# A change to a kernel

A Trainium2 kernel in Tile for eight cores. Each change is traced through the code before it is run; then its result is given, and at the end why.

## The inputs

From the reference program:

~~~python
D_MODEL = 1024
BATCH = 1
SEQ = 2048
DEPTH = 1
CHUNK = 64
GROUP_W = 512
N_GROUPS = 3
D_MIX = N_GROUPS * GROUP_W
H_A = 4
DH_A = GROUP_W // H_A
CONV_K = 4
POOL_WINDOWS = (2, 4, 8, 16)
N_POOL = len(POOL_WINDOWS)
DC_B = GROUP_W // N_POOL
H_C = 4
DH_C = GROUP_W // H_C
N_MEM = 256
EPS = 1e-6
_SIZES = (2 * GROUP_W, GROUP_W, GROUP_W, GROUP_W, 2 * H_A, GROUP_W, GROUP_W, GROUP_W, GROUP_W)
N_IN = sum(_SIZES)
_OFFS = tuple(int(v) for v in np.cumsum(_SIZES)[:-1])
kernel_name = "hybrid_mlstm_pool_memattn_block"
_drawn_inputs = setup_float32
def setup_float32(seed: int = 0) -> dict:
    key = jax.random.key(0)
    ks = jax.random.split(key, 16)
    nrm = jax.random.normal
    f32 = jnp.float32
    x = nrm(ks[0], (BATCH, SEQ, D_MODEL), f32)
    mem = nrm(ks[1], (BATCH, N_MEM, D_MODEL), f32)
    norm_g = 1.0 + 0.1 * nrm(ks[2], (DEPTH, D_MODEL), f32)
    w_in = nrm(ks[3], (DEPTH, D_MODEL, N_IN), f32) * D_MODEL ** -0.5
    b_i = 0.1 * nrm(ks[4], (DEPTH, H_A), f32)
    b_f = jnp.linspace(3.0, 6.0, H_A, dtype=f32)[None, :] + 0.1 * nrm(ks[5], (DEPTH, H_A), f32)
    b_gates = jnp.concatenate([b_i, b_f], axis=-1)
    conv_w = nrm(ks[6], (DEPTH, CONV_K, 2 * GROUP_W), f32) * CONV_K ** -0.5
    conv_b = 0.02 * nrm(ks[7], (DEPTH, 2 * GROUP_W), f32)
    mlstm_norm_g = 1.0 + 0.1 * nrm(ks[8], (DEPTH, GROUP_W), f32)
    pool_w = nrm(ks[9], (DEPTH, N_POOL, DC_B, DC_B), f32) * DC_B ** -0.5
    pool_scale = 1.0 + 0.1 * nrm(ks[10], (DEPTH, GROUP_W), f32)
    mem_norm_g = 1.0 + 0.1 * nrm(ks[11], (DEPTH, D_MODEL), f32)
    w_mem_kv = nrm(ks[12], (DEPTH, D_MODEL, 2 * GROUP_W), f32) * D_MODEL ** -0.5
    w_out = nrm(ks[13], (DEPTH, D_MIX, D_MODEL), f32) * D_MIX ** -0.5
    final_norm_g = 1.0 + 0.1 * nrm(ks[14], (D_MODEL,), f32)
    return {"x": x, "mem": mem, "norm_g": norm_g, "w_in": w_in, "b_gates": b_gates,
            "conv_w": conv_w, "conv_b": conv_b, "mlstm_norm_g": mlstm_norm_g,
            "pool_w": pool_w, "pool_scale": pool_scale, "mem_norm_g": mem_norm_g,
            "w_mem_kv": w_mem_kv, "w_out": w_out, "final_norm_g": final_norm_g}
def setup_float32(seed=0):
    import zlib
    import numpy as np
    out = dict(_drawn_inputs(seed))
    spreads = {}
    factors = {'conv_b': 24.902, 'mem_norm_g': 8.0, 'mlstm_norm_g': 4.166, 'pool_scale': 4.37}
    for name, (base, spread) in spreads.items():
        noise = np.random.default_rng([zlib.crc32(name.encode()), seed]).standard_normal(out[name].shape)
        drawn = base * np.exp(spread * noise) if base else spread * noise
        out[name] = __import__('jax').numpy.asarray(drawn.astype(out[name].dtype))
    for name, factor in factors.items():
        out[name] = (out[name] * factor).astype(out[name].dtype)
    return out
def setup_inputs():
    return {k: jnp.asarray(v).astype(jnp.bfloat16) for k, v in setup_float32(0).items()}
~~~

## The kernel

This version passes the check below. Parts that the changes do not touch are left out, as marked.

~~~python
import numpy as np
import concourse.bass as bass
from concourse import mybir
from concourse.libnrt import (
    PhysicalAddress,
    get_dma_mask_from_physical,
    logical_to_physical_core_id,
)
BF = mybir.dt.bfloat16
F32 = mybir.dt.float32
ALU = mybir.AluOpType
ACT = mybir.ActivationFunctionType
AX = mybir.AxisListType
HALO = 16
NT = 256
NX = NT + HALO
NQ = NT + 3
EPS = 1e-6
QC = 0.25 / float(np.sqrt(128.0))
NEG = -1.0e30
O_Q, O_K, O_V, O_O, O_ZA, O_G, O_U, O_ZB, O_QC, O_ZC = 0, 512, 1024, 1536, 2048, 2560, 2568, 3080, 3592, 4104
WINS = (2, 4, 8, 16)
def input_shard_spec():
    return {"w_mem_kv": (None, None, ("core_a", "core_b", "hbm"))}
def rank_table():
    t = np.zeros((8, 128, 96), np.float32)
    for r in range(8):
# ... lines 28 to 33 left out
        for g, w in enumerate(WINS):
# ... lines 35 to 37 left out
def kernel(tc, ins, outs):
    nc = tc.nc
    out = outs[0]
    P = 128
    x2 = ins["x"][0]
    w_in = ins["w_in"][0].rearrange("(ko p) n -> p ko n", p=P)
    w_out = ins["w_out"][0].rearrange("(ko p) n -> p ko n", p=P)
    wkv_d = ins["w_mem_kv"][0].rearrange("(ko p) n -> p ko n", p=P)
    table = nc.inline_tensor(rank_table(), name="ranktab")
    spid = nc.sync.partition_id()
    apid = nc.scalar.partition_id()
    E = mybir.EngineType
    with (
        tc.sbuf_pool(name="cst", bufs=1) as cp,
        tc.sbuf_pool(name="wts", bufs=1) as wp,
        tc.sbuf_pool(name="wk", bufs=2) as wk,
        tc.psum_pool(name="pj", bufs=5) as pj,
        tc.psum_pool(name="tp", bufs=3) as tp,
        tc.tile_pool(name="dr", bufs=1, space=bass.MemoryType.DRAM) as dr,
# ... lines 57 to 68 stand in the diff
        x_h = x2.rearrange("(t p) d -> p t d", p=HALO)
        nc.sync.dma_start(out=xm[:, 0:1, :], in_=x_t[:, bass.ds(spid * 2, 1), :])
        nc.sync.dma_start(out=xm[:, 1:2, :], in_=x_t[:, bass.ds(spid * 2 + 1, 1), :])
        nc.sync.dma_start(out=xh[:], in_=x_h[:, bass.ds((spid * 16 + 127) % 128, 1), :])
# ... lines 73 to 79 stand in the diff
        def wload(name, lo, after=None):
            t = wp.tile([P, 8, 512], BF, name=name, tag="w", bufs=NW)
            d = nc.sync.dma_start(out=t[:], in_=w_in[:, :, lo : lo + 512])
            if after is not None:
                tc.add_manual_dep(d.ins, after.ins.name, mybir.DependencyInfo(mybir.DependencyClass.Sync, mybir.DependencyReason.DATA), reason="pace")
            return t
        NW = 5
        w_v = wload("w_v", O_V)
        w_k = wload("w_k", O_K)
        memt = cp.tile([P, 2, 1024], BF, name="memt", tag="memres")
        nc.sync.dma_start(out=memt[:], in_=ins["mem"][0].rearrange("(t p) d -> p t d", p=P))
# ... lines 91 to 105 stand in the diff
        nc.gpsimd.memset(v1[:, :, :, 128:129], 1.0)
        ones8 = cp.tile([4, 8], F32, name="ones8")
        nc.vector.memset(ones8[:], 1.0)
        phi = cp.tile([4, 9], F32, name="phi")
        nc.vector.memset(phi[:, 0:1], 0.0)
        fold = cp.tile([P, P], F32, name="fold")
        for i in range(2):
            nc.gpsimd.tensor_tensor(out=fold[:, 64 * i : 64 * i + 64], in0=idf[:, 0:64], in1=idf[:, 64:128], op=ALU.add)
        def rs_act(rs, ssq):
            nc.scalar.activation(out=rs, in_=ssq, func=ACT.Ln, scale=1.0 / 1024, bias=epst[0 : ssq.shape[0], :])
            nc.scalar.activation(out=rs, in_=rs, func=ACT.Exp, scale=-0.5)
        xT = cp.tile([P, 8, NX], BF, name="xT")
        ssx = cp.tile([P, 3], F32, name="ssx")
        rsx = cp.tile([P, 3], F32, name="rsx")
        junka = wk.tile([P, 1024], BF, name="junka", tag="junka", bufs=1)
        junkd = wk.tile([P, 1024], BF, name="junkd", tag="xsh", bufs=1)
        nc.scalar.activation(out=junka[:], in_=xm[:, 0, :], func=ACT.Square, accum_out=ssx[:, 0:1])
        rs_act(rsx[:, 0:1], ssx[:, 0:1])
        nc.vector.scalar_tensor_tensor(out=junkd[:], in0=xm[:, 1, :], scalar=1.0, in1=xm[:, 1, :], op0=ALU.mult, op1=ALU.mult, accum_out=ssx[:, 1:2])
        rs_act(rsx[:, 1:2], ssx[:, 1:2])
        nc.scalar.activation(out=junka[0:HALO, :], in_=xh[:], func=ACT.Square, accum_out=ssx[0:HALO, 2:3])
        rs_act(rsx[0:HALO, 2:3], ssx[0:HALO, 2:3])
# ... lines 128 to 138 stand in the diff
        xs1 = wk.tile([P, 1024], BF, name="xs", tag="xs", bufs=2)
        nc.vector.tensor_scalar(out=xs1[:], in0=xm[:, 1, :], scalar1=rsx[:, 1:2], scalar2=None, op0=ALU.mult)
        xsh = wk.tile([HALO, 1024], BF, name="xsh", tag="xsh", bufs=1)
        nc.vector.tensor_scalar(out=xsh[:], in0=xh[:], scalar1=rsx[0:HALO, 2:3], scalar2=rt[0:HALO, 0:1], op0=ALU.mult, op1=ALU.mult)
        def put_T(xs, np_, col):
            ps = tp.tile([P, 8, np_], BF, name="tpx", tag="tp")
            for k in range(8):
                nc.tensor.transpose(out=ps[:, k, :], in_=xs[0:np_, k * P : (k + 1) * P], identity=idb[0:np_, 0:np_])
            nd = 5 if np_ == P else 8
            nc.vector.tensor_tensor(out=xT[:, 0:nd, col : col + np_], in0=ps[:, 0:nd, :], in1=gcol[:, 0:nd].unsqueeze(2).to_broadcast([P, nd, np_]), op=ALU.mult)
            for k in range(nd, 8):
                nc.scalar.activation(out=xT[:, k, col : col + np_], in_=ps[:, k, :], func=ACT.Copy, scale=gcol[:, k : k + 1])
# ... lines 151 to 166 stand in the diff
                nc.tensor.matmul(ps[:, 0:n], lhsT=w[:, k, lo : lo + P], rhs=xT[:, k, NX - n :], start=(k == 0), stop=(k == 7))
            return ps
        def proj_R(w, t):
            ps = pj.tile([P, 512], F32, name="pjR", tag="pj")
            for k in range(8):
# ... lines 172 to 174 left out
        c_all = cp.tile([P, 8, 516], BF, name="c_all")
        kv_all = cp.tile([P, 8, 256], BF, name="kv_all")
        ev0 = cp.tile([P, 7, 1024], BF, name="ev0")
        ev1 = cp.tile([P, 7, 2, 512], BF, name="ev1")
        with tc.collective(
            replica_groups=[list(range(8))],
            shared_outs=[g_all[:], c_all[:], kv_all[:], ev0[:], ev1[:]],
            sems=3 + 21,
        ) as cc:
# ... lines 184 to 189 left out
            for k in range(8):
                nc.tensor.matmul(gp[0:36, 0:NT], lhsT=wg[:, k, :], rhs=xT[:, k, HALO:], start=(k == 0), stop=(k == 7))
            fa = cp.tile([64, NT], F32, name="fa", tag="faemr")
            fm_ = cp.tile([64, NT], F32, name="fm_")
            f_ = slice(32, 36)
            nc.scalar.activation(out=fa[f_, :], in_=gp[f_, 0:NT], func=ACT.Abs, bias=bg[f_, :])
# ... lines 196 to 201 stand in the diff
            nc.vector.scalar_tensor_tensor(out=ar[:], in0=gp[0:4, 0:NT], scalar=bg[0:4, :], in1=Fc[:], op0=ALU.add, op1=ALU.subtract)
            Am = cp.tile([4, NT], F32, name="Am")
            nc.vector.tensor_tensor_scan(out=Am[:], data0=ar[:], data1=ar[:], initial=NEG, op0=ALU.max, op1=ALU.max)
            gsend = cp.tile([4, 2], F32, name="gsend")
            nc.vector.tensor_copy(out=gsend[:, 0:1], in_=Fc[:, NT - 1 : NT])
            gs_i = nc.vector.tensor_copy(out=gsend[:, 1:2], in_=Am[:, NT - 1 : NT])
            nam = cp.tile([4, 1], F32, name="nam")
            nc.vector.tensor_scalar(out=nam[:], in0=Am[:, NT - 1 : NT], scalar1=-1.0, scalar2=None, op0=ALU.mult)
# ... lines 210 to 220 left out
            def conv_a(w, dst, h, blk):
                ps = proj_T(w, h * P, NQ)
                ac = wk.tile([P, NT], F32, name="cacc", tag="cacc", bufs=3)
                nc.scalar.activation(out=ac[:], in_=ps[:, 0:NT], func=ACT.Identity, scale=cols[:, C_CW + blk : C_CW + blk + 1], bias=cols[:, C_CB + blk : C_CB + blk + 1])
                for j in range(1, 4):
                    nc.vector.scalar_tensor_tensor(out=ac[:], in0=ps[:, j : j + NT], scalar=cols[:, C_CW + 8 * j + blk : C_CW + 8 * j + blk + 1], in1=ac[:], op0=ALU.mult, op1=ALU.add)
                pend.append((dst, h, blk, ac))
            def conv_t():
                dst, h, blk, ac = pend.pop(0)
                th = wk.tile([P, NT], F32, name="cth", tag="cth", bufs=3)
                nc.scalar.activation(out=th[:], in_=ac[:], func=ACT.Tanh, scale=(0.5 / QC if blk < 4 else 0.5))
                pend2.append((dst, h, th, ac))
            def conv_f():
                dst, h, th, ac = pend2.pop(0)
# ... lines 235 to 252 stand in the diff
            for t in range(2):
                xs = wk.tile([P, 1024], BF, name="xs", tag="xs", bufs=2)
                nc.gpsimd.tensor_scalar(out=xs[:], in0=memt[:, t, :], scalar1=mrs[:, t : t + 1], scalar2=None, op0=ALU.mult)
                mxs.append(xs)
            conv_a(w_k, kT, 3, 7)
            conv_t()
            conv_f()
            cps = tp.tile([P, 32], F32, name="cps", tag="tp")
            for t in range(2):
                nc.tensor.transpose(out=cps[:, t * 4 : t * 4 + 4], in_=ar[:, t * P : (t + 1) * P], identity=idf[0:4, 0:4])
                nc.tensor.transpose(out=cps[:, 8 + t * 4 : 12 + t * 4], in_=wr[:, t * P : (t + 1) * P], identity=idf[0:4, 0:4])
            acol = cp.tile([P, 2, 4], F32, name="acol")
            wcol = cp.tile([P, 2, 4], F32, name="wcol")
            nc.vector.tensor_copy(out=acol[:], in_=cps[:, 0:8].rearrange("p (t h) -> p t h", t=2))
            nc.vector.tensor_copy(out=wcol[:], in_=cps[:, 8:16].rearrange("p (t h) -> p t h", t=2))
            conv_t()
# ... lines 269 to 275 stand in the diff
                nc.scalar.activation(out=u[:], in_=ps[:, 0:NX], func=ACT.Copy)
                cur, lo, w = u, 0, 1
                while w < WINS[g]:
                    nxt = wk.tile([P, NX], F32, name=f"s{w}", tag=("sA" if w in (1, 4) else "sB"), bufs=1)
                    n = NX - lo - w
                    nc.gpsimd.tensor_tensor(out=nxt[:, lo + w : NX], in0=cur[:, lo + w : NX], in1=cur[:, lo : lo + n], op=ALU.add)
# ... lines 282 to 292 stand in the diff
                    nc.tensor.transpose(out=ps[:, k, :], in_=mxs[t][:, k * P : (k + 1) * P], identity=idb[:])
                nc.scalar.activation(out=memT[:, :, t * P : (t + 1) * P], in_=ps[:], func=ACT.Copy)
            kr = cp.tile([P, 2, 4, 128], BF, name="kr", tag="krqe")
            def kr_block(h):
                ps = tp.tile([P, 2, P], BF, name="tpk", tag="tp")
                for t in range(2):
                    nc.tensor.transpose(out=ps[:, t, :], in_=kT[:, h, t * P : (t + 1) * P], identity=idb[:])
                for t in range(2):
                    nc.vector.tensor_scalar(out=kr[:, t, h, :], in0=ps[:, t, :], scalar1=wcol[:, t, h : h + 1], scalar2=None, op0=ALU.mult)
            u_block(0)
            kr_block(0)
# ... lines 304 to 310 stand in the diff
            cl = cp.tile([P, 516], BF, name="cl")
            for h in range(4):
                ps = pj.tile([P, 512], F32, name="pjc", tag="pj")
                for t in range(2):
                    nc.tensor.matmul(ps[:, 0:129], lhsT=kr[:, t, h, :], rhs=v1[:, t, h, :], start=(t == 0), stop=(t == 1))
                nc.scalar.activation(out=cl[:, h * 129 : (h + 1) * 129], in_=ps[:, 0:129], func=ACT.Copy)
            mp = pj.tile([P, 512], F32, name="pjm", tag="pj")
            for k in range(8):
# ... lines 319 to 325 stand in the diff
            ps = tp.tile([P, NT], BF, name="tpm2", tag="tp")
            for t in range(2):
                nc.tensor.transpose(out=ps[:, t * P : (t + 1) * P], in_=tmpT[:, t * P : (t + 1) * P], identity=idb[:])
            tmpR = cp.tile([P, NT], BF, name="tmpR")
            nc.vector.tensor_scalar(out=tmpR[:], in0=ps[:], scalar1=rt[:, 18:19], scalar2=None, op0=ALU.mult)
            kvs = cp.tile([P, NT], BF, name="kvs")
            nc.vector.scalar_tensor_tensor(out=kvs[:], in0=tmpT[:], scalar=rt[:, 17:18], in1=tmpR[:], op0=ALU.mult, op1=ALU.add)
# ... lines 333 to 339 stand in the diff
            nc.vector.tensor_tensor(out=gsc[:], in0=gsc[:], in1=rt[0:4, 1:9], op=ALU.add)
            mgx = cp.tile([4, 1], F32, name="mgx")
            nc.vector.tensor_reduce(out=mgx[:], in_=gsc[:], op=ALU.max, axis=AX.X)
            nc.vector.tensor_scalar(out=mgx[:], in0=mgx[:], scalar1=0.0, scalar2=None, op0=ALU.max)
            ftm = cp.tile([4, 8], F32, name="ftm")
            mpv = cp.tile([4, 1], F32, name="mpv")
            nc.vector.tensor_tensor(out=ftm[:], in0=g_all[:, :, 0], in1=rt[0:4, 9:17], op=ALU.mult)
            nc.vector.tensor_reduce(out=mpv[:], in_=ftm[:], op=ALU.add, axis=AX.X)
            nc.vector.tensor_tensor(out=mpv[:], in0=mpv[:], in1=mgx[:], op=ALU.add)
# ... lines 349 to 351 left out
            nc.vector.tensor_scalar(out=rb[:, 0:NT], in0=Am[:], scalar1=mpv[:], scalar2=-1.0, op0=ALU.max, op1=ALU.mult)
            nc.vector.tensor_copy(out=rb[:, 256:257], in_=mpv[:])
            nc.vector.tensor_scalar(out=gsc[:], in0=gsc[:], scalar1=mgx[:], scalar2=None, op0=ALU.subtract)
            nc.scalar.activation(out=rb[:, 257:265], in_=gsc[:], func=ACT.Exp)
            emr = cp.tile([4, NT], F32, name="emr", tag="faemr")
            nc.vector.tensor_tensor(out=emr[:], in0=rb[:, 0:NT], in1=Fc[:], op=ALU.subtract)
            nc.scalar.activation(out=emr[:], in_=emr[:], func=ACT.Exp)
            rbd = dr.tile([4, RB], F32, name="rbd")
# ... lines 360 to 366 stand in the diff
                nc.scalar.activation(out=qcT[:, h, :], in_=ps[:, 0:NT], func=ACT.Copy, scale=float(128.0**-0.5))
            conv_a(w_q, qT, 0, 0)
            qc_block(0)
            conv_a(w_q, qT, 1, 1)
            conv_t()
# ... lines 372 to 384 left out
            nc.sync.dma_start(out=plw[:], in_=ins["pool_w"][0].rearrange("g c d -> c g d"))
            mg = cp.tile([P, 512], BF, name="mg")
            nc.sync.dma_start(out=mg[:], in_=ins["mlstm_norm_g"][0].partition_broadcast(P))
            w_za = wload("w_za", O_ZA)
            w_o = wload("w_o", O_O)
            gf = cp.tile([P, 1024], BF, name="gf")
            nc.sync.dma_start(out=gf[:], in_=ins["final_norm_g"][:].partition_broadcast(P))
# ... lines 392 to 394 left out
            for hf in range(2):
                hs = slice(64 * hf, 64 * hf + 64)
                nc.sync.dma_start(out=gf2[hs, :], in_=ins["final_norm_g"][hf * 512 : hf * 512 + 512].partition_broadcast(64))
                nc.sync.dma_start(out=x2t[hs, :, :], in_=x_q[:, bass.ds(spid * 4 + 2, 2), hf * 512 : hf * 512 + 512])
            wo = []
            for i in range(3):
                t = wp.tile([P, 4, 1024], BF, name=f"wo{i}", tag="w", bufs=NW)
                j = (i + 1) % 3
                nc.sync.dma_start(out=t[:], in_=w_out[:, 4 * j : 4 * j + 4, :])
                wo.append(t)
# ... lines 405 to 407 left out
            def w_block(h):
                nc.scalar.activation(out=WT[:, h, 0:256], in_=bc[:, h, 0:256], func=ACT.Exp, bias=acol[:, 0, h : h + 1])
                nc.scalar.activation(out=WT[:, h, 256:384], in_=bc[:, h, 128:256], func=ACT.Exp, bias=acol[:, 1, h : h + 1])
                for d in range(2):
                    blk = WT[:, h, 256 * d : 256 * d + 128]
                    nc.gpsimd.affine_select(out=blk, in_=blk, pattern=[[1, P]], compare_op=ALU.is_ge, fill=0.0, base=0, channel_multiplier=-1)
            def silu2(dst, ps, n):
                th = wk.tile([P, 512], F32, name="zth", tag="zth", bufs=2)
                nc.scalar.activation(out=th[:, 0:n], in_=ps[:, 0:n], func=ACT.Tanh, scale=0.5)
                nc.vector.scalar_tensor_tensor(out=dst, in0=th[:, 0:n], scalar=1.0, in1=ps[:, 0:n], op0=ALU.add, op1=ALU.mult)
            ycT = cp.tile([P, 4, NT], BF, name="ycT")
            pns, ptss = {}, {}
            def att_s(h):
# ... lines 421 to 427 stand in the diff
                for t in range(2):
                    nc.scalar.activation(out=pn[:, t, :], in_=sp[:, t * 256 : (t + 1) * 256], func=ACT.Exp, bias=nmx[:, t : t + 1], accum_out=sm[:, t : t + 1])
                pns[h] = (pn, sm)
            def att_n(h):
                pn, sm = pns[h]
                nc.vector.reciprocal(out=sm[:], in_=sm[:])
                for t in range(2):
                    nc.vector.tensor_scalar(out=pn[:, t, :], in0=pn[:, t, :], scalar1=sm[:, t : t + 1], scalar2=None, op0=ALU.mult)
            def att_t(h):
                pn, sm = pns[h]
                pt = tp.tile([P, 2, NT], BF, name="tpp", tag="tp")
                for t in range(2):
                    for m in range(2):
                        nc.tensor.transpose(out=pt[:, m, t * P : (t + 1) * P], in_=pn[:, t, m * P : (m + 1) * P], identity=idb[:])
                pts = wk.tile([P, 2, NT], BF, name="pts", tag="pts", bufs=3)
                if h % 2 == 0:
                    nc.vector.tensor_copy(out=pts[:], in_=pt[:])
                else:
                    nc.scalar.activation(out=pts[:], in_=pt[:], func=ACT.Copy)
                ptss[h] = pts
            def att_y(h):
                ps = pj.tile([P, 512], F32, name="pjy", tag="pj")
                for m in range(2):
                    nc.tensor.matmul(ps[:, 0:NT], lhsT=kv_all[:, 4 + h, m * P : (m + 1) * P], rhs=ptss[h][:, m, :], start=(m == 0), stop=(m == 1))
                nc.vector.scalar_tensor_tensor(out=ycT[:, h, :], in0=ps[:, 0:NT], scalar=0.5, in1=szc[:, h, :], op0=ALU.mult, op1=ALU.mult)
            szc = cp.tile([P, 4, NT], BF, name="szc")
            def zc_block(h):
                ps = proj_T(w_zc, h * P, NT)
                silu2(szc[:, h, :], ps, NT)
            ST = cp.tile([P, 4, 384], BF, name="ST")
            def s_block(h):
                ps = pj.tile([P, 512], F32, name="pjs", tag="pj")
                nc.tensor.matmul(ps[:, 0:256], lhsT=kT[:, h, 0:P], rhs=qT[:, h, :], start=True, stop=True)
                nc.tensor.matmul(ps[:, 256:384], lhsT=kT[:, h, P:NT], rhs=qT[:, h, P:NT], start=True, stop=True)
                nc.vector.tensor_tensor(out=ST[:, h, :], in0=ps[:, 0:384], in1=WT[:, h, :], op=ALU.mult)
            def qe_block(h):
                eb = wk.tile([P, NT], BF, name="eb", tag="eb")
                nc.scalar.activation(out=eb[:], in_=bc[:, h, 0:256], func=ACT.Exp, bias=bc[:, h, 256:257])
# ... lines 466 to 481 stand in the diff
                ps = proj_T(w_zb, g * P, NT)
                szb = wk.tile([P, NT], BF, name="szb", tag="szb", bufs=2)
                silu2(szb[:], ps, NT)
                szbs[g] = szb
            def yb_block(g):
                ps2 = pj.tile([P, 512], F32, name="pjp", tag="pj")
                nc.tensor.matmul(ps2[:, 0:NT], lhsT=plw[:, g, :], rhs=pTs[g][:], start=True, stop=True)
                nc.vector.scalar_tensor_tensor(out=ybT[:, g, :], in0=ps2[:, 0:NT], scalar=cols[:, C_PS + g : C_PS + g + 1], in1=szbs[g][:], op0=ALU.mult, op1=ALU.mult)
            zc_block(0)
            att_s(0)
# ... lines 492 to 531 stand in the diff
            st = {}
            nc.gpsimd.tensor_scalar(out=mg[:], in0=mg[:], scalar1=0.25, scalar2=None, op0=ALU.mult)
            def za_block(t):
                ps = proj_R(w_za, t)
                silu2(gza[:, t, :], ps, 512)
                nc.gpsimd.tensor_tensor(out=gza[:, t, :], in0=gza[:, t, :], in1=mg[:], op=ALU.mult)
# ... lines 538 to 540 left out
            def h_block(t):
                pr = wk.tile([P, 4, 128], F32, name="pr", tag="pr", bufs=2)
                den = wk.tile([P, 4], F32, name="den", tag="den", bufs=2)
                ssq = wk.tile([P, 4], F32, name="hss", tag="hss", bufs=2)
                for hp in range(2):
                    ps = pj.tile([P, 2, 256], F32, name="pjh", tag="pj")
                    for i in range(2):
# ... lines 548 to 554 left out
                        nc.tensor.matmul(o_, lhsT=qE[:, h, t * P : (t + 1) * P], rhs=cprev[:, h, :], start=False, stop=True)
                    hs = slice(2 * hp, 2 * hp + 2)
                    nc.vector.scalar_tensor_tensor(
                        out=pr[:, hs, :], in0=tho[:, t, hp * 256 : (hp + 1) * 256].rearrange("p (h d) -> p h d", h=2),
                        scalar=1.0, in1=ps[:, :, 0:128], op0=ALU.add, op1=ALU.mult)
                    nc.vector.scalar_tensor_tensor(out=den[:, hs], in0=ps[:, :, 128], scalar=-1.0, in1=emc[:, t, hs], op0=ALU.mult, op1=ALU.max)
                    nc.vector.tensor_tensor(out=den[:, hs], in0=ps[:, :, 128], in1=den[:, hs], op=ALU.max)
                    for i in range(2):
                        h = 2 * hp + i
                        junk = wk.tile([P, 128], BF, name="hjunk", tag="hjunk")
                        nc.scalar.activation(out=junk[:], in_=pr[:, h, :], func=ACT.Square, accum_out=ssq[:, h : h + 1])
                nc.vector.tensor_tensor(out=den[:], in0=den[:], in1=den[:], op=ALU.mult)
                nc.vector.tensor_scalar(out=den[:], in0=den[:], scalar1=EPS, scalar2=None, op0=ALU.mult)
                st[t] = (pr, den, ssq)
            def rh_block(t):
                pr, den, ssq = st[t]
                rh = wk.tile([P, 4], F32, name="rh", tag="rh", bufs=2)
                nc.vector.scalar_tensor_tensor(out=rh[:], in0=ssq[:], scalar=1.0 / 512, in1=den[:], op0=ALU.mult, op1=ALU.add)
                nc.scalar.activation(out=rh[:], in_=rh[:], func=ACT.Ln)
                nc.scalar.activation(out=rh[:], in_=rh[:], func=ACT.Exp, scale=-0.5)
                ya = wk.tile([P, 512], BF, name="ya", tag="ya", bufs=2)
                for h in range(4):
                    nc.vector.scalar_tensor_tensor(out=ya[:, h * P : (h + 1) * P], in0=pr[:, h, :], scalar=rh[:, h : h + 1], in1=gza[:, t, h * P : (h + 1) * P], op0=ALU.mult, op1=ALU.mult)
                st[t] = ya
            def ya_block(t):
                ps = tp.tile([P, 4, P], BF, name="tpy", tag="tp")
                for h in range(4):
                    nc.tensor.transpose(out=ps[:, h, :], in_=st[t][:, h * P : (h + 1) * P], identity=idb[:])
                nc.scalar.activation(out=yaT[:, :, t * P : (t + 1) * P], in_=ps[:], func=ACT.Copy)
            cps2 = tp.tile([P, 32], F32, name="cps2", tag="tp")
            for t in range(2):
                nc.tensor.transpose(out=cps2[:, t * 4 : t * 4 + 4], in_=emr[:, t * P : (t + 1) * P], identity=idf[0:4, 0:4])
# ... lines 587 to 593 stand in the diff
            za_block(0)
            h_block(1)
            za_block(1)
# ... lines 597 to 604 stand in the diff
            def send(buf, src, base):
                for arm in tc.SwitchCoreId([E.Pool], n=256):
                    lg = lambda r: logical_to_physical_core_id(arm.logical - arm.logical % 8 + r, arm.node_id_4, trn_type="TRN2")
                    me = arm.logical % 8
                    dst, s = lg(0), int(arm) % 128
                    if me == 0:
                        cc.wait_entry_barrier(synchronizes=[buf])
                        for r in range(1, 8):
                            n = bin(get_dma_mask_from_physical(lg(r), dst)).count("1")
                            cc.wait_inc(s_o[base + r - 1], n, acquire=[buf[:, r - 1]])
                    else:
                        pa = PhysicalAddress.from_phys(dst)
                        cc.remote_dma(buf[:, me - 1], src, remote_sem=s_o[base + me - 1], pid=pa.pnc, routing_id=pa.rid,
                                      dma_engine_mask=get_dma_mask_from_physical(s, dst))
            xn = wk.tile([P, 1024], F32, name="xn", tag="xn", bufs=1)
            ssq = wk.tile([P, 4], F32, name="oss", tag="oss", bufs=1)
            pss = [pj.tile([P, 512], F32, name=f"pjo{i}", tag="pj") for i in range(2)]
# ... lines 622 to 626 left out
                    for hf in range(2):
                        nc.tensor.matmul(pss[hf][:], lhsT=yT[:, k, 0:P], rhs=wt[:, k, hf * 512 : hf * 512 + 512], start=(wi == 0 and k == 0), stop=(wi == 2 and k == 3))
            for hf in range(2):
                hsl = slice(hf * 512, hf * 512 + 512)
                nc.vector.tensor_tensor(out=xn[:, hsl], in0=pss[hf][:], in1=xm[:, 0, hsl], op=ALU.add)
                nc.scalar.activation(out=junka[:, 0:512], in_=xn[:, hsl], func=ACT.Square, accum_out=ssq[:, hf : hf + 1])
# ... lines 633 to 640 stand in the diff
                    wt, yT = seq[wi]
                    for k in range(4):
                        for hf in range(2):
                            nc.tensor.matmul(ps[64 * hf : 64 * hf + 64, :], lhsT=yT[:, k, rsl], rhs=wt[:, k, hf * 512 : hf * 512 + 512], start=(wi == 0 and k == 0), stop=(wi == 2 and k == 3))
            def z_a(a, ps):
                xn1 = wk.tile([P, 512], F32, name="xn1", tag="xn1", bufs=2)
                sq1 = wk.tile([P, 1], F32, name="sq1", tag="sq1", bufs=2)
                nc.vector.tensor_tensor(out=xn1[:], in0=ps[:], in1=x2t[:, a, :], op=ALU.add)
                nc.scalar.activation(out=junka[:, 0:512], in_=xn1[:], func=ACT.Square, accum_out=sq1[:])
                return xn1, sq1
            def z_b(a, xn1, sq1):
                rs1 = wk.tile([P, 1], F32, name="rs1", tag="rs1", bufs=2)
                fp = tp.tile([P, 1], F32, name="tpf", tag="tp")
                nc.tensor.matmul(fp[:], lhsT=fold[:], rhs=sq1[:], start=True, stop=True)
                rs_act(rs1[:], fp[:])
                nc.vector.scalar_tensor_tensor(out=res1[:, a, :], in0=xn1[:], scalar=rs1[:], in1=gf2[:], op0=ALU.mult, op1=ALU.mult)
                send(ev1[:, :, a, :], res1[:, a, :], 7 + 7 * a)
            def z_out(a):
                for hf, eng, pid in ((0, nc.sync, spid), (1, nc.scalar, apid)):
                    hs, hsl = slice(64 * hf, 64 * hf + 64), slice(hf * 512, hf * 512 + 512)
                    eng.dma_start(out=out1[:, 0, 2 + a, hsl], in_=res1[hs, a, :], cond=(pid < 1))
                    for g in ((0, 1, 2), (3, 4, 5, 6)):
                        eng.dma_start(out=out1[:, 1 + g[0] : 2 + g[-1], 2 + a, hsl], in_=ev1[hs, g[0] : g[-1] + 1, a, :], cond=(pid < 1))
            z0 = pj.tile([P, 512], F32, name="pjz", tag="pj")
            z_mm(0, z0, (0, 1, 2))
            t0 = z_a(0, z0)
            z1 = pj.tile([P, 512], F32, name="pjz", tag="pj")
            z_mm(1, z1, (0, 1))
            z_b(0, *t0)
# ... lines 670 to 676 stand in the diff
            z_out(1)
~~~

## The check

Each version is built for the chip and then run in the instruction-level simulator with its race detector on. The run must end, and the outputs must be finite and agree with the reference within bounds. A version can fail by a data race, a semaphore race, a deadlock, NaN or inf, wrong values, a read of memory that it has not written, or a refusal by the build. The simulator fills memory that was never written with NaN and refuses most reads of bytes that still belong to an earlier tile. Tile gives a tile its slot at its first write; tiles of one tag take their slots in the order in which the code first writes them, while other ready work may be reordered; a deadlock over slots is found when the kernel is built.

## Change 1, to the kernel above

~~~diff
--- before.py
+++ after.py
@@ -57,12 +57,20 @@
         tc.manual_schedule(engines={E.PE, E.Activation, E.DVE, E.Pool, E.SP}),
     ):
         nc.scalar.preload_act_table_set("natural_log_exp_and_others")
-        vecs = cp.tile([60, P], BF, name="vecs")
-        nc.scalar.dma_start(out=vecs[0:8, :], in_=ins["norm_g"][0].rearrange("(k p) -> k p", p=P))
-        nc.scalar.dma_start(out=vecs[8:16, :], in_=ins["mem_norm_g"][0].rearrange("(k p) -> k p", p=P))
-        nc.scalar.dma_start(out=vecs[16:24, :], in_=ins["conv_b"][0].rearrange("(k p) -> k p", p=P))
-        nc.scalar.dma_start(out=vecs[24:28, :], in_=ins["pool_scale"][0].rearrange("(k p) -> k p", p=P))
-        nc.scalar.dma_start(out=vecs[28:60, :], in_=ins["conv_w"][0].rearrange("j (k p) -> (j k) p", p=P))
+        vec_a = cp.tile([16, P], BF, name="vec_a")
+        nc.scalar.dma_start(out=vec_a[0:8, :], in_=ins["norm_g"][0].rearrange("(k p) -> k p", p=P))
+        nc.scalar.dma_start(out=vec_a[8:16, :], in_=ins["mem_norm_g"][0].rearrange("(k p) -> k p", p=P))
+        idf = cp.tile([P, P], F32, name="idf")
+        nc.gpsimd.memset(idf[:], 1.0)
+        nc.gpsimd.affine_select(out=idf[:], in_=idf[:], pattern=[[-1, P]], compare_op=ALU.is_equal, fill=0.0, base=0, channel_multiplier=1)
+        idb = cp.tile([P, P], BF, name="idb")
+        nc.vector.tensor_copy(out=idb[:], in_=idf[:])
+        epst = cp.tile([P, 1], F32, name="epst")
+        nc.gpsimd.memset(epst[:], EPS)
+        vec_b = cp.tile([44, P], BF, name="vec_b")
+        nc.gpsimd.dma_start(out=vec_b[0:8, :], in_=ins["conv_b"][0].rearrange("(k p) -> k p", p=P))
+        nc.gpsimd.dma_start(out=vec_b[8:12, :], in_=ins["pool_scale"][0].rearrange("(k p) -> k p", p=P))
+        nc.gpsimd.dma_start(out=vec_b[12:44, :], in_=ins["conv_w"][0].rearrange("j (k p) -> (j k) p", p=P))
         xm = cp.tile([P, 2, 1024], BF, name="xm")
         xh = cp.tile([HALO, 1024], BF, name="xh", tag="cfxh")
         x_t = x2.rearrange("(t p) d -> p t d", p=P)
@@ -73,7 +81,7 @@
         rt = cp.tile([P, 96], F32, name="rt")
         nc.sync.dma_start(out=rt[:], in_=table[bass.ds(spid, 1), :, :].rearrange("a p k -> p (a k)"))
         wgt = cp.tile([P, 8, 8], BF, name="wgt")
-        nc.gpsimd.dma_start(out=wgt[:], in_=w_in[:, :, O_G : O_G + 8])
+        nc.sync.dma_start(out=wgt[:], in_=w_in[:, :, O_G : O_G + 8])
         bgt = cp.tile([64, 1], BF, name="bgt")
         nc.gpsimd.dma_start(out=bgt[0:4, :], in_=ins["b_gates"][0, 0:4].unsqueeze(1))
         nc.gpsimd.dma_start(out=bgt[32:36, :], in_=ins["b_gates"][0, 4:8].unsqueeze(1))
@@ -91,15 +99,8 @@
         wkv = wp.tile([P, 8, 128], BF, name="wkv")
         nc.sync.dma_start(out=wkv[:], in_=wkv_d)
         w_u = wload("w_u", O_U)
-        idf = cp.tile([P, P], F32, name="idf")
-        nc.gpsimd.memset(idf[:], 1.0)
-        nc.gpsimd.affine_select(out=idf[:], in_=idf[:], pattern=[[-1, P]], compare_op=ALU.is_equal, fill=0.0, base=0, channel_multiplier=1)
-        idb = cp.tile([P, P], BF, name="idb")
-        nc.vector.tensor_copy(out=idb[:], in_=idf[:])
         mhalf = cp.tile([P, 8], F32, name="mhalf")
         nc.gpsimd.memset(mhalf[:], -0.5)
-        epst = cp.tile([P, 1], F32, name="epst")
-        nc.gpsimd.memset(epst[:], EPS)
         wg = cp.tile([P, 8, 36], BF, name="wg")
         nc.vector.memset(wg[:], 0.0)
         v1 = cp.tile([P, 2, 4, 129], BF, name="v1")
@@ -128,11 +129,11 @@
         wps = pj.tile([P, 512], F32, name="pjw", tag="pj")
         for i in range(8):
             nc.tensor.matmul(wps[:], lhsT=xm[:, 0, 0:P], rhs=xm[:, 0, 0:512], start=True, stop=True)
+        C_NG, C_MG, C_CB, C_PS, C_CW = 0, 8, 16, 24, 28
+        cols = cp.tile([P, 60], F32, name="cols")
         vps = tp.tile([P, 64], BF, name="tpv", tag="tp")
-        nc.tensor.transpose(out=vps[:, 0:60], in_=vecs[:], identity=idb[0:60, 0:60])
-        cols = cp.tile([P, 60], F32, name="cols")
-        nc.vector.tensor_copy(out=cols[:], in_=vps[:, 0:60])
-        C_NG, C_MG, C_CB, C_PS, C_CW = 0, 8, 16, 24, 28
+        nc.tensor.transpose(out=vps[:, 0:16], in_=vec_a[:], identity=idb[0:16, 0:16])
+        nc.vector.tensor_copy(out=cols[:, 0:16], in_=vps[:, 0:16])
         gcol = cols[:, C_NG : C_NG + 8]
         xs0 = wk.tile([P, 1024], BF, name="xs", tag="xs", bufs=2)
         nc.vector.tensor_scalar(out=xs0[:], in0=xm[:, 0, :], scalar1=rsx[:, 0:1], scalar2=None, op0=ALU.mult)
@@ -151,16 +152,19 @@
         put_T(xs0, P, HALO)
         put_T(xs1, P, HALO + P)
         put_T(xsh, HALO, 0)
+        vps = tp.tile([P, 64], BF, name="tpv2", tag="tp")
+        nc.tensor.transpose(out=vps[:, 0:44], in_=vec_b[:], identity=idb[0:44, 0:44])
+        bg = cp.tile([64, 1], F32, name="bg")
+        nc.vector.tensor_copy(out=bg[0:4, :], in_=bgt[0:4, :])
+        nc.vector.tensor_copy(out=bg[32:36, :], in_=bgt[32:36, :])
+        nc.vector.tensor_copy(out=wg[:, :, 0:4], in_=wgt[:, :, 0:4])
+        nc.vector.tensor_copy(out=wg[:, :, 32:36], in_=wgt[:, :, 4:8])
+        nc.vector.tensor_copy(out=cols[:, 16:60], in_=vps[:, 0:44])
         nc.vector.tensor_scalar(out=cols[:, C_CB : C_CB + 4], in0=cols[:, C_CB : C_CB + 4], scalar1=QC, scalar2=None, op0=ALU.mult)
         for j in range(4):
             c0 = C_CW + 8 * j
             nc.vector.tensor_scalar(out=cols[:, c0 : c0 + 4], in0=cols[:, c0 : c0 + 4], scalar1=QC, scalar2=None, op0=ALU.mult)
         nc.vector.tensor_scalar(out=cols[:, C_PS : C_PS + 4], in0=cols[:, C_PS : C_PS + 4], scalar1=0.5, scalar2=None, op0=ALU.mult)
-        bg = cp.tile([64, 1], F32, name="bg")
-        nc.vector.tensor_copy(out=bg[0:4, :], in_=bgt[0:4, :])
-        nc.vector.tensor_copy(out=bg[32:36, :], in_=bgt[32:36, :])
-        nc.vector.tensor_copy(out=wg[:, :, 0:4], in_=wgt[:, :, 0:4])
-        nc.vector.tensor_copy(out=wg[:, :, 32:36], in_=wgt[:, :, 4:8])
         def proj_T(w, lo, n=NX):
             ps = pj.tile([P, 512], F32, name="pjT", tag="pj")
             for k in range(8):
@@ -196,6 +200,9 @@
             nc.vector.tensor_scalar(out=fm_[f_, :], in0=gp[f_, 0:NT], scalar1=bg[f_, :], scalar2=0.0, op0=ALU.add, op1=ALU.min)
             nc.scalar.activation(out=fa[f_, :], in_=fa[f_, :], func=ACT.Exp, scale=-1.0)
             nc.scalar.activation(out=fa[f_, :], in_=fa[f_, :], func=ACT.Ln, bias=1.0)
+            msq = cp.tile([P, 2], F32, name="msq")
+            for t in range(2):
+                nc.scalar.activation(out=junka[:], in_=memt[:, t, :], func=ACT.Square, accum_out=msq[:, t : t + 1])
             Fc = cp.tile([4, NT], F32, name="Fc")
             nc.vector.tensor_tensor_scan(out=Fc[:], data0=fm_[f_, :], data1=fa[f_, :], initial=0.0, op0=ALU.add, op1=ALU.subtract)
             ar = cp.tile([4, NT], F32, name="ar")
@@ -235,18 +242,15 @@
                 nc.vector.scalar_tensor_tensor(out=dst[:, h, :], in0=th[:], scalar=1.0, in1=ac[:], op0=ALU.add, op1=ALU.mult)
             pend2 = []
             memT = cp.tile([P, 8, NT], BF, name="memT")
-            msq = cp.tile([P, 2], F32, name="msq")
             mrs = cp.tile([P, 2], F32, name="mrs")
             nc.gpsimd.tensor_tensor(out=wkv[:], in0=wkv[:], in1=cols[:, C_MG : C_MG + 8].unsqueeze(2).to_broadcast([P, 8, 128]), op=ALU.mult)
             conv_a(w_k, kT, 0, 4)
             conv_a(w_k, kT, 1, 5)
             conv_t()
             conv_f()
-            nc.scalar.activation(out=junka[:], in_=memt[:, 0, :], func=ACT.Square, accum_out=msq[:, 0:1])
             conv_a(w_k, kT, 2, 6)
             conv_t()
             conv_f()
-            nc.scalar.activation(out=junka[:], in_=memt[:, 1, :], func=ACT.Square, accum_out=msq[:, 1:2])
             nc.gpsimd.tensor_scalar(out=mrs[:], in0=msq[:], scalar1=1.0 / 1024, scalar2=EPS, op0=ALU.mult, op1=ALU.add)
             nc.gpsimd.tensor_tensor(out=mrs[:], in0=mrs[:], in1=mhalf[:, 0:2], op=ALU.pow)
             mxs = []
@@ -269,7 +273,7 @@
             conv_f()
             w_zc = wload("w_zc", O_ZC)
             w_zb = wload("w_zb", O_ZB)
-            us, pTs = [], []
+            pTs = []
             def u_block(g):
                 ps = proj_T(w_u, g * P)
                 u = wk.tile([P, NX], F32, name="u", tag="u", bufs=2)
@@ -282,11 +286,9 @@
                     cur, lo, w = nxt, lo + w, 2 * w
                 nc.gpsimd.tensor_tensor(out=cur[:, 16:32], in0=cur[:, 16:32], in1=rt[:, 32 + g * 16 : 48 + g * 16], op=ALU.mult)
                 pT = wk.tile([P, NT], BF, name="pT", tag="pT", bufs=4)
-                us.append((cur, u, pT, g))
+                nc.gpsimd.tensor_scalar(out=cur[:, 16:NX], in0=cur[:, 16:NX], scalar1=1.0 / WINS[g], scalar2=None, op0=ALU.mult)
+                nc.gpsimd.tensor_tensor(out=pT[:], in0=cur[:, 16:NX], in1=u[:, 16:NX], op=ALU.subtract)
                 pTs.append(pT)
-            def u_fin():
-                cur, u, pT, g = us.pop(0)
-                nc.vector.scalar_tensor_tensor(out=pT[:], in0=cur[:, 16:NX], scalar=1.0 / WINS[g], in1=u[:, 16:NX], op0=ALU.mult, op1=ALU.subtract)
             def m_block(t):
                 ps = tp.tile([P, 8, P], BF, name="tpm", tag="tp")
                 for k in range(8):
@@ -304,7 +306,6 @@
             kr_block(1)
             m_block(0)
             u_block(1)
-            u_fin()
             kr_block(2)
             kr_block(3)
             m_block(1)
@@ -319,7 +320,6 @@
                 nc.tensor.matmul(mp[:, 0:NT], lhsT=wkv[:, k, :], rhs=memT[:, k, :], start=(k == 0), stop=(k == 7))
             tmpT = cp.tile([P, NT], BF, name="tmpT")
             nc.scalar.activation(out=tmpT[:], in_=mp[:, 0:NT], func=ACT.Copy)
-            u_fin()
             inc = cc.remote_dma_broadcast_einops(c_all[:], cl[:], remote_sem=s_c, repeat="R p f -> S p R f")
             cc.wait_inc(s_c, inc, acquire=[c_all[:]])
             u_block(2)
@@ -333,7 +333,6 @@
             inc = cc.remote_dma_broadcast_einops(kv_all[:], kvs[:], remote_sem=s_kv, repeat="R p f -> S p R f")
             cc.wait_inc(s_kv, inc, acquire=[kv_all[:]])
             u_block(3)
-            u_fin()
             gsc = cp.tile([4, 8], F32, name="gsc")
             nc.vector.tensor_tensor_scan(out=phi[:, 1:9], data0=ones8[:], data1=g_all[:, :, 0], initial=0.0, op0=ALU.mult, op1=ALU.add)
             nc.vector.tensor_tensor(out=gsc[:], in0=g_all[:, :, 1], in1=phi[:, 0:8], op=ALU.subtract)
@@ -360,7 +359,6 @@
             nc.scalar.dma_start(out=rbd[:], in_=rb[:])
             bc = cp.tile([P, 4, RB], F32, name="bc")
             nc.scalar.dma_start(out=bc[:], in_=rbd[:].partition_broadcast(P))
-            u_fin()
             qcT = cp.tile([P, 4, NT], BF, name="qcT")
             def qc_block(h):
                 ps = proj_T(w_qc, h * P, NT)
@@ -421,7 +419,7 @@
                 sp = pj.tile([P, 512], F32, name="pja", tag="pj")
                 nmx = wk.tile([P, 2], F32, name="nmx", tag="nmx", bufs=4)
                 sm = wk.tile([P, 2], F32, name="sm", tag="sm", bufs=4)
-                pn = wk.tile([P, 2, 256], BF, name="pn", tag="pn", bufs=3)
+                pn = wk.tile([P, 2, 256], BF, name="pn", tag="pn", bufs=4)
                 for t in range(2):
                     nc.tensor.matmul(sp[:, t * 256 : (t + 1) * 256], lhsT=qcT[:, h, t * P : (t + 1) * P], rhs=kv_all[:, h, :], start=True, stop=True)
                 nc.vector.tensor_reduce(out=nmx[:], in_=sp[:].rearrange("p (t m) -> p t m", t=2), op=ALU.max, axis=AX.X, negate=True)
@@ -466,16 +464,24 @@
                 nc.gpsimd.tensor_tensor(out=qE[:, h, :], in0=qT[:, h, :], in1=eb[:], op=ALU.mult)
             cprev = cp.tile([P, 4, 129], BF, name="cprev")
             cf = cp.tile([P, 4, 129], F32, name="cf", tag="cfxh")
-            def c_block(rs_):
-                for r in rs_:
-                    src = c_all[:, r, :].rearrange("p (h d) -> p h d", h=4)
-                    wsc = bc[:, :, 257 + r : 258 + r].to_broadcast([P, 4, 129])
+            def c_dve(h):
+                for r in range(7):
+                    src = c_all[:, r, h * 129 : (h + 1) * 129]
+                    wsc = bc[:, h, 257 + r : 258 + r]
                     if r == 0:
-                        nc.gpsimd.tensor_tensor(out=cf[:], in0=src, in1=wsc, op=ALU.mult)
+                        nc.vector.tensor_scalar(out=cf[:, h, :], in0=src, scalar1=wsc, scalar2=None, op0=ALU.mult)
                     else:
-                        ct = wk.tile([P, 4, 129], F32, name="ct", tag="ct", bufs=1)
+                        nc.vector.scalar_tensor_tensor(out=(cprev if r == 6 else cf)[:, h, :], in0=src, scalar=wsc, in1=cf[:, h, :], op0=ALU.mult, op1=ALU.add)
+            def c_pool():
+                for r in range(7):
+                    src = c_all[:, r, 258:516].rearrange("p (h d) -> p h d", h=2)
+                    wsc = bc[:, 2:4, 257 + r : 258 + r].to_broadcast([P, 2, 129])
+                    if r == 0:
+                        nc.gpsimd.tensor_tensor(out=cf[:, 2:4, :], in0=src, in1=wsc, op=ALU.mult)
+                    else:
+                        ct = wk.tile([P, 2, 129], F32, name="ct", tag="ct", bufs=1)
                         nc.gpsimd.tensor_tensor(out=ct[:], in0=src, in1=wsc, op=ALU.mult)
-                        nc.gpsimd.tensor_tensor(out=(cprev if r == 6 else cf)[:], in0=cf[:], in1=ct[:], op=ALU.add)
+                        nc.gpsimd.tensor_tensor(out=(cprev if r == 6 else cf)[:, 2:4, :], in0=cf[:, 2:4, :], in1=ct[:], op=ALU.add)
             ybT = cp.tile([P, 4, NT], BF, name="ybT")
             szbs = {}
             def zb_block(g):
@@ -492,40 +498,38 @@
             w_block(0)
             zc_block(1)
             att_s(1)
+            w_block(1)
             att_n(0)
-            w_block(1)
-            s_block(0)
             zc_block(2)
             att_s(2)
+            w_block(2)
             att_n(1)
-            w_block(2)
-            s_block(1)
+            zc_block(3)
             att_t(0)
-            zc_block(3)
+            att_s(3)
             w_block(3)
-            s_block(2)
             att_n(2)
+            zb_block(0)
             att_t(1)
-            qe_block(0)
-            qe_block(1)
-            zb_block(0)
             att_y(0)
-            att_s(3)
-            s_block(3)
-            qe_block(2)
-            qe_block(3)
-            c_block(range(7))
+            for h in range(4):
+                qe_block(h)
+            c_pool()
+            att_n(3)
             zb_block(1)
+            att_t(2)
+            att_y(1)
+            c_dve(0)
+            zb_block(2)
             yb_block(0)
-            att_t(2)
-            att_n(3)
-            att_y(1)
-            zb_block(2)
-            yb_block(1)
             att_t(3)
             att_y(2)
             zb_block(3)
-            yb_block(2)
+            yb_block(1)
+            att_y(3)
+            s_block(0)
+            s_block(1)
+            c_dve(1)
             gza = cp.tile([P, 2, 512], BF, name="gza")
             tho = cp.tile([P, 2, 512], BF, name="tho")
             yaT = cp.tile([P, 4, NT], BF, name="yaT")
@@ -587,7 +591,9 @@
             emc = cp.tile([P, 2, 4], F32, name="emc")
             nc.vector.tensor_copy(out=emc[:], in_=cps2[:, 0:8].rearrange("p (t h) -> p t h", t=2))
             o_block(0)
-            att_y(3)
+            s_block(2)
+            s_block(3)
+            yb_block(2)
             yb_block(3)
             o_block(1)
             h_block(0)
@@ -597,8 +603,9 @@
             nc.scalar.preload_act_table_set("natural_log_exp_and_others")
             rh_block(0)
             rh_block(1)
-            res0 = cp.tile([P, 1024], BF, name="res0")
-            res1 = cp.tile([P, 2, 512], BF, name="res1")
+            res = cp.tile([P, 2048], BF, name="res", tag="memres")
+            res0 = res[:, 0:1024]
+            res1 = res[:, 1024:2048].rearrange("p (a n) -> p a n", a=2)
             out0 = out[0].rearrange("(r t p) d -> p r t d", t=2, p=P)
             out1 = out[0].rearrange("(r t p) d -> p r t d", t=4, p=64)
             seq = ((wo_b, ybT), (wo_c, ycT), (wo_a, yaT))
@@ -633,8 +640,8 @@
             rs = wk.tile([P, 1], F32, name="ors", tag="ors", bufs=1)
             nc.vector.tensor_tensor(out=ssq[:, 2:3], in0=ssq[:, 0:1], in1=ssq[:, 1:2], op=ALU.add)
             rs_act(rs[:], ssq[:, 2:3])
-            nc.vector.scalar_tensor_tensor(out=res0[:], in0=xn[:], scalar=rs[:], in1=gf[:], op0=ALU.mult, op1=ALU.mult)
-            send(ev0, res0[:], 0)
+            nc.vector.scalar_tensor_tensor(out=res0, in0=xn[:], scalar=rs[:], in1=gf[:], op0=ALU.mult, op1=ALU.mult)
+            send(ev0, res0, 0)
             def z_mm(a, ps, wis):
                 rsl = slice(P + 64 * a, P + 64 * a + 64)
                 for wi in wis:
@@ -670,7 +677,7 @@
             z_mm(1, z1, (2,))
             t1 = z_a(1, z1)
             z_b(1, *t1)
-            nc.sync.dma_start(out=out0[:, 0, 0, :], in_=res0[:], cond=(spid < 1))
+            nc.sync.dma_start(out=out0[:, 0, 0, :], in_=res0, cond=(spid < 1))
             for g in ((0, 1), (2, 3), (4, 5, 6)):
                 nc.sync.dma_start(out=out0[:, 1 + g[0] : 2 + g[-1], 0, :], in_=ev0[:, g[0] : g[-1] + 1, :], cond=(spid < 1))
             z_out(0)
~~~

### Trace

1. The diff, in order.
 - Hunk 1: `vecs` [60,P] becomes `vec_a` [16,P] (two DMAs on Activation) and `vec_b` [44,P] (three DMAs on Pool). `idf`, `idb` and `epst` move up.
 - Hunks 2 and 3: the `wgt` load moves to SP; the old constants go.
 - Hunk 4: `cols[:, 0:16]` is filled from a transpose of `vec_a`.
 - Hunk 5: after `put_T`, tile `tpv2` (tag "tp") fills `cols[:, 16:60]`; `bg` and `wg` copies move.
 - Hunks 6 and 7: the `msq` squares move up to the gate code.
 - Hunks 8 to 13: `u_fin` goes; its arithmetic moves from DVE into `u_block` on Pool.
 - Hunk 14: tag "pn" goes from 3 to 4 slots.
 - Hunk 15: `c_block` splits into `c_dve(h)` and `c_pool()`; `ct` halves.
 - Hunks 16 and 17: the attention, z, s, c and pool blocks are reordered.
 - Hunks 18 to 20: `res0` and `res1` become views of `res`, tag "memres".

2. Column constants. Do the new row offsets agree with the indices? `vec_a` rows 0:8 and 8:16 give C_NG=0 and C_MG=8. `vec_b` rows 0:8, 8:12, 12:44 land at columns 16, 24, 28, which match C_CB, C_PS, C_CW. 16+44=60, the width of `cols`. The transposes write 16 and 44 bf16 elements, unit step and even counts, so the 2-byte transpose pairing the Trainium skill describes for PSUM is met. Is any column of 16:60 read early? `put_T` reads only `gcol`, columns 0:8. The QC and 0.5 scalings are printed after `nc.vector.tensor_copy(out=cols[:, 16:60], in_=vps[:, 0:44])`. This closes.

3. Gate operands. `bg` and `wg` are copied before `gp` is formed in the collective block; `wg` is zeroed by `nc.vector.memset(wg[:], 0.0)` ahead. `epst` is set before the first `rs_act`. The `wgt` DMA writes the same bytes from a different queue, and the copies read the tile, so Tile's wait follows it. Closed.

4. `msq`. Two Square activations write `junka` and accumulate into `msq[:, t:t+1]`. The next user is the Pool `mrs` pair, later in the text; both columns are written by then. `memt` is DMA-loaded above. Closed.

5. Pool window arithmetic. For g=0, `cur` is `s1` in "sA"; Pool multiplies columns 16:272 by 1/2 and subtracts `u[:, 16:272]` into `pT`, 256 columns. All operands are SBUF, so Pool can reach them. Does u_block(1) wait on something behind it? Its `s1` needs the "sA" slot whose last reader is now the preceding Pool subtract, ahead on Pool. For g=3 the tiles go sA, sB, sA, sB, each released by an earlier Pool add. `u` has two slots, released by the same subtracts. `pT` has four for four blocks. Closed.

6. State fold. `c_pool` covers heads 2:4, source columns 258:516, reshaped [P,2,129]; `c_dve(0)` and `c_dve(1)` cover columns 0:129 and 129:258. r=0 writes `cf`, r=1 to 5 update it, r=6 writes `cprev`. The scalar `bc[:, h, 257 + r : 258 + r]` is [P,1]. All four heads of `cprev` precede `h_block(0)`. `cf` shares its slot with `xh`, whose readers are at the top of the kernel. Closed.

7. Attention order. `att_n(h)` follows `att_s(h)`, `att_t(h)` follows `att_n(h)`, `att_y(h)` follows `att_t(h)`: for h=3, `att_s(3)`, `att_n(3)`, `att_t(3)`, `att_y(3)`. "pts" has 3 slots; the fourth write is `att_t(3)`, after `att_y(0)` has read the first. `s_block(2)` and `s_block(3)` stand before `h_block(0)`. Closed.

8. Tag "szb". The unchanged line is `szb = wk.tile([P, NT], BF, name="szb", tag="szb", bufs=2)`. Its first write is the DVE instruction in `silu2`, and its reader is the DVE instruction in `yb_block`, `in1=szbs[g][:]`. In the old order the calls ran zb0, zb1, yb0, zb2, yb1, zb3, yb2, so never more than two were alive. The new order is zb0, zb1, zb2, yb0, zb3, yb1, then yb2 and yb3.
 - zb0: takes slot 0.
 - zb1: takes slot 1.
 - zb2: needs slot 0 again, free only after `yb_block(0)`'s DVE instruction.

 Is that reader ahead of the writer on DVE? No. The code prints `zb_block(2)` and then `yb_block(0)`.

9. Can the reader overtake? Both instructions are on DVE, and the kernel opens `tc.manual_schedule(engines={E.PE, E.Activation, E.DVE, E.Pool, E.SP})`, which names DVE. Read as keeping the written order on the named engines, the third `szb` write waits for a release that needs a later instruction of its own engine. The Trainium skill says VectorE's queue is strict FIFO, so an emitted order cannot be undone on the chip. The only way out would be a scheduler that lifts `yb_block(0)` over a blocked DVE instruction. Its other inputs, `plw`, `pTs[0]` and `cols`, do not depend on zb2, so a free schedule could do it. How strictly the manual schedule orders DVE is not shown in the code, and the Trainium skill does not say.

10. Does an engine-crossing wait excuse the same pattern? In the old code, `u_block(1)`'s Pool write of "sA" waited for the DVE `u_fin` printed after it. That wait crossed from Pool to DVE, so the two queues could both advance. Here writer and reader share DVE, so there is no second queue to advance. zb3 repeats the shape: it needs `szb` 1's slot, read by `yb_block(1)`, printed after it.

11. "pn" with 4 slots adds one tile of 2*256*2 = 1024 bytes, while `ct` shrinks by 2*129*4 = 1032 bytes and separate `res0`, `res1` go. Space does not grow there.

12. "memres". `memt` is last read by Pool when making `mxs`; `res` is first written at `res0` near the end. The two views take columns 0:1024 and 1024:2048, so the remote send of `res0` and later writes of `res1` are disjoint. Some tile lines are left out, but no printed line puts another tile in this tag. Closed.

13. Weighing. Offsets, first writers, Pool operands, the split fold and the shared "memres" slot all hold. The one fault is in step 8: three live `szb` tiles in two slots, with the release behind the waiting write on DVE. If DVE keeps its written order, it is met on every schedule, as a slot deadlock found when the kernel is built. The remaining doubt is whether the builder may hoist `yb_block(0)`. The forecast is a deadlock at `zb_block(2)`.

Verdict before the run: it deadlocks (chance of passing: 17 in 100).

### Result

The version deadlocked.

~~~text
concourse.bass_interp.DeadlockException: Deadlock detected!
Tile pjy_979 (needed by I-980, InstMatmult from kernel.py::449) is waiting for a slot of tag 'pj' of pool 'pj' (bufs=5); all of that tag's slots are held by pjT_936, pjT_963, pjp_949, pjp_976, pjy_959.
Tile szb_945 (needed by I-948, InstTensorScalarPtr from kernel.py::415) is waiting for a slot of tag 'szb' (without tag= or offset=, a tile's tag is its name) of pool 'wk' (bufs=2); all of that tag's slots are held by szb_856, szb_914.
If the tiles on a line above must be live at the same time, raise bufs= for their tag or give some of them another tag.
Core 0, ins I-951, InstTensorScalarPtr from kernel.py::495 deadlocked waiting for instruction I-948, InstTensorScalarPtr from kernel.py::415 to start in instruction I-951
Core 0, ins I-962, InstTensorScalarPtr from kernel.py::450 deadlocked waiting for instruction I-951, InstTensorScalarPtr from kernel.py::495 to start in instruction I-962
Core 0, ins I-975, InstTensorScalarPtr from kernel.py::415 deadlocked waiting for instruction I-948, InstTensorScalarPtr from kernel.py::415 to start in instruction I-975
Core 0, ins I-975, InstTensorScalarPtr from kernel.py::415 deadlocked waiting for instruction I-962, InstTensorScalarPtr from kernel.py::450 to start in instruction I-975
Core 0, ins I-978, InstTensorScalarPtr from kernel.py::495 deadlocked waiting for instruction I-975, InstTensorScalarPtr from kernel.py::415 to start in instruction I-978
Core 0, ins I-981, InstMatmult from kernel.py::449 deadlocked waiting for instruction I-980, InstMatmult from kernel.py::449 to start in instruction I-981
Core 0, ins I-982, InstTensorScalarPtr from kernel.py::450 deadlocked waiting for instruction I-981, InstMatmult from kernel.py::449 to complete in instruction I-982
Core 0, ins I-982, InstTensorScalarPtr from kernel.py::450 deadlocked waiting for instruction I-978, InstTensorScalarPtr from kernel.py::495 to start in instruction I-982
[cut]
~~~

## Trying a fix

Step 8 found it: `szb_945` is the tile of `zb_block(2)`, written by I-948; `szb_856` and `szb_914` are those of blocks 0 and 1; I-951 is `yb_block(0)`. I-975 and the `pj` line follow. At most three are live, so three slots keep the new order.

~~~diff
--- before.py
+++ after.py
@@ -487,5 +487,5 @@
             def zb_block(g):
                 ps = proj_T(w_zb, g * P, NT)
-                szb = wk.tile([P, NT], BF, name="szb", tag="szb", bufs=2)
+                szb = wk.tile([P, NT], BF, name="szb", tag="szb", bufs=3)
                 silu2(szb[:], ps, NT)
                 szbs[g] = szb
~~~

The third tile takes a free slot; the fourth, in zb_block(3), waits for yb_block(0), which is printed before it. The slot adds 512 bytes per partition, while the shared res slot saves 4096 over res0 and res1. The pj queue then drains in written order. The remaining risk is a second fault after this point, such as a race in the left-out lines or wrong values in the split fold; the printed order shows none. Chance of passing: 88 in 100.

The patched version passed the check.

The run confirms that three "szb" slots let the new order be built and pass; the patched version was not run on a chip. The patch cures the fault for the check and adds no order. It gives up 512 bytes per partition and no part of the change. Printing `yb_block(0)` before `zb_block(2)` and `yb_block(1)` before `zb_block(3)` would also mend it with two slots; no run tested that.

## Why change 1 failed

A tile takes its slot at its first write. Under `tc.manual_schedule`, which names `E.DVE`, the message shows the later DVE reader waiting for the blocked DVE write to start, so the written order is kept. The rule comes from the message together with the code. Before the change, each `yb_block` stood ahead of the `zb_block` that needed its slot, which kept two slots enough.

On a chip. The build stops while the instructions are being ordered, so no program exists and nothing reaches a chip.

The trace in hindsight. The forecast was right, and by the real cause. Step 8 decided it. One detail of step 5 is wrong, without effect on the fault: for g=3 the first "sA" slot is released by the Pool subtract of `u_block(2)`, the last reader of its `s4`, and not by a Pool add; it is still earlier on Pool, so the conclusion of that step holds. Step 9 left open whether the scheduler may lift `yb_block(0)` over the blocked write; the result settles that it did not. The patched version passed with the order of calls unchanged, so no second fault that the check can find stood behind this one.

To carry over. When calls are reordered under a manual schedule, find for each first write into a full tag the last uses that can free a slot. If every slot is held and each such use comes later on the writer's own engine, where the schedule names that engine, or itself waits for something behind the write, the order cannot be built. A wait for a use printed later on another engine is harmless when that use does not depend on anything behind the write.
